# A change to a kernel

A Trainium2 kernel in raw Bass. Each change is traced through the code before it is run; then its result is given, and at the end why.

## The inputs

From the reference program:

~~~python
D_MODEL = 1024
BATCH = 1
SEQ = 512
DEPTH = 2
CHUNK = 64
N_MIXERS = 2
N_LAYERS_A = (DEPTH + 1) // 2
N_LAYERS_B = DEPTH // 2
EPS = 1e-6
DN_HEADS = 8
DN_DK = 128
DN_DV = 128
DN_CONV = 4
DN_QK = DN_HEADS * DN_DK
DN_V = DN_HEADS * DN_DV
DN_CONV_DIM = 2 * DN_QK + DN_V
DN_IN = DN_CONV_DIM + DN_V + 2 * DN_HEADS
SW_HEADS = 16
SW_KV_HEADS = 4
SW_HEAD_DIM = 64
SW_GROUPS = SW_HEADS // SW_KV_HEADS
SW_WINDOW = 128
SW_WINDOW_CHUNKS = SW_WINDOW // CHUNK
SW_IN = (SW_HEADS + 2 * SW_KV_HEADS) * SW_HEAD_DIM
ROPE_THETA = 10000.0
D_FF = 4 * D_MODEL
PLE_DIM = 256
kernel_name = "hybrid_deltanet_swa_sink_encoder"
_drawn_inputs = setup_inputs
def setup_inputs(seed: int = 0) -> dict:
    key = jax.random.key(seed)
    ks = jax.random.split(key, 24)
    f32 = jnp.float32
    nrm = lambda k, shape, scale: jax.random.normal(k, shape, f32) * scale
    return {
        "x": nrm(ks[0], (BATCH, SEQ, D_MODEL), 1.0),
        "p": nrm(ks[1], (DEPTH, BATCH, SEQ, PLE_DIM), 1.0),
        "positions": jax.random.randint(ks[2], (BATCH, 1), 0, 4096, jnp.int32)
                     + jnp.arange(SEQ, dtype=jnp.int32)[None, :],
        "norm_mix": 1.0 + nrm(ks[3], (DEPTH, D_MODEL), 0.02),
        "norm_mlp": 1.0 + nrm(ks[4], (DEPTH, D_MODEL), 0.02),
        "norm_ple": 1.0 + nrm(ks[5], (DEPTH, D_MODEL), 0.02),
        "norm_final": 1.0 + nrm(ks[6], (D_MODEL,), 0.02),
        "dn_w_in": nrm(ks[7], (N_LAYERS_A, D_MODEL, DN_IN), D_MODEL ** -0.5),
        "dn_conv_w": nrm(ks[8], (N_LAYERS_A, DN_CONV, DN_CONV_DIM), DN_CONV ** -0.5),
        "dn_a_log": jnp.log(jax.random.uniform(ks[9], (N_LAYERS_A, DN_HEADS), f32, 1.0, 16.0)),
        "dn_dt_bias": 1.0 + nrm(ks[10], (N_LAYERS_A, DN_HEADS), 0.1),
        "dn_norm_w": 1.0 + nrm(ks[11], (N_LAYERS_A, DN_DV), 0.02),
        "dn_w_out": nrm(ks[12], (N_LAYERS_A, DN_V, D_MODEL), DN_V ** -0.5),
        "sw_w_in": nrm(ks[13], (N_LAYERS_B, D_MODEL, SW_IN), D_MODEL ** -0.5),
        "sw_b_in": nrm(ks[14], (N_LAYERS_B, SW_IN), 0.02),
        "sw_sinks": nrm(ks[15], (N_LAYERS_B, SW_HEADS), 0.5),
        "sw_w_out": nrm(ks[16], (N_LAYERS_B, SW_HEADS * SW_HEAD_DIM, D_MODEL), (SW_HEADS * SW_HEAD_DIM) ** -0.5),
        "sw_b_out": nrm(ks[17], (N_LAYERS_B, D_MODEL), 0.02),
        "mlp_w_up": nrm(ks[18], (DEPTH, D_MODEL, D_FF), D_MODEL ** -0.5),
        "mlp_w_down": nrm(ks[19], (DEPTH, D_FF, D_MODEL), D_FF ** -0.5),
        "ple_w_proj": nrm(ks[20], (DEPTH, PLE_DIM, D_MODEL), PLE_DIM ** -0.5),
        "ple_w_gate": nrm(ks[21], (DEPTH, D_MODEL, D_MODEL), D_MODEL ** -0.5),
    }
def setup_inputs(seed=0):
    import zlib
    import numpy as np
    out = dict(_drawn_inputs(seed))
    spreads = {}
    factors = {'norm_mix': 3.163,
     'norm_mlp': 2.704,
     'norm_ple': 64.0,
     'norm_final': 7.349,
     'dn_dt_bias': 43.844,
     'dn_norm_w': 5.718,
     'sw_b_in': 13.629,
     'sw_sinks': 64.0,
     'sw_b_out': 39.712,
     'dn_a_log': 5.94}
    for name, (base, spread) in spreads.items():
        noise = np.random.default_rng([zlib.crc32(name.encode()), seed]).standard_normal(out[name].shape)
        drawn = base * np.exp(spread * noise) if base else spread * noise
        out[name] = __import__('jax').numpy.asarray(drawn.astype(out[name].dtype))
    for name, factor in factors.items():
        out[name] = (out[name] * factor).astype(out[name].dtype)
    return out
~~~

## The kernel

This version passes the check below. Parts that the changes do not touch are left out, as marked.

~~~python
import math
from contextlib import ExitStack
import numpy as np
import concourse.bass as bass
from concourse import mybir
F32 = mybir.dt.float32
F32R = mybir.dt.float32r
I32 = mybir.dt.int32
ALU = mybir.AluOpType
ACT = mybir.ActivationFunctionType
AX = mybir.AxisListType.X
P = 128
D = 1024
S = 512
KT = D // P
NT = S // P
CH = 64
EPS = 1e-6
HEADS_A = 8
CONV = 4
GATE_COLS = 2 * HEADS_A
EARLY = HEADS_A - 2
HD = 64
KVH = 4
GRP = 4
HALF = HD // 2
# ... lines 27 to 32 left out
SCALE = HD ** -0.5
TWO_PI = (6.28125, 0.0019350051879882812, 3.019916050561733e-07)
def hybrid_trunk(nc, x, p, positions, norm_mix, norm_mlp, norm_ple, norm_final,
# ... lines 36 to 39 left out
    with ctx:
        def sb(name, shape, dt=F32):
            return ctx.enter_context(nc.sbuf_tensor(name, shape, dt))
        def sem(name):
            return ctx.enter_context(nc.semaphore(name))
# ... lines 45 to 49 left out
        psum = ctx.enter_context(nc.psum_tensor("psum", [P, 8, S], F32))
        bank = [psum[:, i, :] for i in range(8)]
        ropeC, ropeS = sb("ropeC", [P, S]), sb("ropeS", [P, S])
        ident = sb("ident", [P, P])
# ... lines 54 to 60 left out
        def rng(i):
            return slice(i * P, (i + 1) * P)
# ... lines 63 to 72 left out
        def load_square(sp, n, view):
            s = n % 2
            dst = wRaw[:, s, :].rearrange("p (k n) -> p k n", k=KT)
# ... lines 76 to 115 left out
        def product(o, wh, wl, xh, xl, first, last):
            nc.tensor.matmul(o, wh, xh, start=first, stop=False)
            nc.tensor.matmul(o, wl, xh, start=False, stop=False)
            return nc.tensor.matmul(o, wh, xl, start=False, stop=last)
# ... lines 120 to 124 left out
        sinks = sb("sinks", [P, KVH, GRP])
# ... lines 126 to 128 left out
        def sbd(name, shape, dt=F32):
            return dn_mem.enter_context(nc.sbuf_tensor(name, shape, dt))
# ... lines 131 to 161 left out
        def consts_sp(sp):
# ... lines 163 to 176 left out
            for j in range(GRP):
                for f in range(2):
                    src = sw_b_in[0, 0:D].rearrange("(g j f i) -> j f g i", g=KVH, j=GRP, f=2)[j:j + 1, f]
                    sp.dma_start(rowsB[R_BQ + 2 * j + f:R_BQ + 2 * j + f + 1, :].rearrange("o (g i) -> o g i", g=KVH), src).then_inc(late_in, 16)
            for f in range(2):
                src = sw_b_in[0, D:D + KVH * HD].rearrange("(o g f i) -> o f g i", o=1, g=KVH, f=2)[:, f]
# ... lines 183 to 238 left out
        def consts_pool(pool):
            g = nc.gpsimd
            def keep(view, base, pattern, cm):
                g.affine_select(out=view, in_=view, compare_op=ALU.is_ge, fill=0.0, base=base,
                                pattern=pattern, channel_multiplier=cm)
                pool.drain()
# ... lines 245 to 313 left out
        def first_tr_act(act):
            act.wait_ge(cols_done, 1)
            nc.scalar.copy(colsA[:], bank[4][:, 0:R_NORMW + 1]).then_inc(cols_ok, 1)
            act.drain()
            for k in range(KT):
                act.wait_ge(x_tr, KT + k + 1)
                nc.scalar.activation(aH[:, k, :], bank[XB[k % 4]], ACT.Copy, scale=gains[:, 0, k:k + 1]).then_inc(x_hi, 1)
# ... lines 321 to 324 left out
        def first_tr_dve(dve):
            dve.wait_ge(cols_ok, 1)
            for k in range(KT):
                dve.wait_ge(x_hi, k + 1)
                nc.vector.scalar_tensor_tensor(out=aL[:, k, :], in0=bank[XB[k % 4]], scalar=gains[:, 0, k:k + 1],
                                               in1=aH[:, k, :].bitcast(F32), op0=ALU.mult, op1=ALU.subtract).then_inc(x_lo, 1)
# ... lines 331 to 344 left out
        def gates_act(act):
            act.wait_ge(const_in, N_CONST)
            nc.scalar.copy(gwH[:], gw[:]).then_inc(gw_hi, 1)
        def gates_act2(act):
            act.wait_ge(gateT_done, 1)
            nc.scalar.copy(kHatT[0:GATE_COLS, :], bank[4][0:GATE_COLS, :]).then_inc(gateT_ok, 1)
            prep_hi(act, 1, 1)
            act.wait_ge(cols_done, 2)
            nc.scalar.copy(colsB[:], bank[7][:, 0:R_BK + 2]).then_inc(cols_ok, 1)
# ... lines 354 to 360 left out
            nc.scalar.activation(gt[:, 3], gt[:, 3], ACT.Tanh, scale=0.5).then_inc(gate_e, 1)
        def gates_act3(act):
            act.wait_ge(gate_cum, 1)
            nc.scalar.activation(gate[:, :, EG_:EL_ + 1, :].rearrange("p h q t -> p q h t"), cums, ACT.Exp).then_inc(gate_e, 1)
        def gates_dve(dve):
            v = nc.vector
            dve.wait_ge(gw_hi, 1)
            v.tensor_tensor(gwL[:], gw[:], gwH[:].bitcast(F32), ALU.subtract).then_inc(gw_lo, 1)
        def gates_dve2(dve):
# ... lines 370 to 372 left out
            v.tensor_tensor(gt[:, 0], logits[:, :, HEADS_A:].rearrange("p t h -> p h t"),
                            dtB[:].unsqueeze(2).to_broadcast([P, HEADS_A, NT]), ALU.add).then_inc(gate_v, 1)
# ... lines 375 to 405 left out
        def gates_pe2(pe):
            pe.wait_ge(rope_ok, 1)
            pe.wait_ge(late_in, N_LATE)
            nc.tensor.transpose(bank[7][:, 0:P], rowsB[:], ident[:]).then_inc(cols_done, 1)
# ... lines 410 to 446 left out
        NL = len(LEVELS)
# ... lines 448 to 498 left out
        def load_dn(sp, h, j):
            for i in range(2):
                dst = wRaw[:, j, i * D:(i + 1) * D].rearrange("p (k n) -> p k n", k=KT)
                sp.dma_start(dst, dn_in_v[:, :, bass.ds(h * P + (2 * j + i) * D, P)]).then_inc(panel_in[j], PANEL_INC // 2)
# ... lines 503 to 507 left out
        def dn_out_sp(sp):
            for m in range(4):
                n = N_DNOUT + m
                sp.wait_ge(panel_lo, n - 1)
                dst = wRaw[:, n % 2, 0:EARLY * 256].rearrange("p (k n) -> p k n", k=EARLY)
                v = dn_w_out[0][0:EARLY * P, 256 * m:256 * m + 256].rearrange("(k p) n -> p k n", p=P)
                for q in range(2):
                    ks = slice(q * EARLY // 2, (q + 1) * EARLY // 2)
                    sp.dma_start(dst[:, ks, :], v[:, ks, :]).then_inc(panel_in[n % 2], PANEL_INC // 2)
# ... lines 517 to 562 left out
        def taps_act(act, h, b, first=False):
# ... lines 564 to 566 left out
            for c in range(CONV):
                last = nc.scalar.activation(taps[:, c, c:S], bank[b % 2][:, 0:S - c], ACT.Copy,
                                            scale=convW[:, CONV - 1 - c, bass.ds(b * HEADS_A + h, 1)])
# ... lines 570 to 577 left out
        def tanh_act(act, h, b):
# ... lines 579 to 581 left out
            nc.scalar.activation(tanhT, taps[:, 0, :], ACT.Tanh, scale=0.5).then_inc(tanh_ok, 1)
# ... lines 583 to 595 left out
        def z_act(act, h):
            act.wait_ge(tile_done, 4 * h + 4)
            act.wait_ge(feat_ok, 4 * h + 2)
            nc.scalar.activation(tanhT, bank[1], ACT.Tanh, scale=0.5).then_inc(tanh_ok, 1)
# ... lines 600 to 612 left out
        def dn_step_pe(pe, b, a, p, s, out0=None):
# ... lines 614 to 622 left out
            a_ = 1 - s
            def walk(n):
# ... lines 625 to 630 left out
                nc.tensor.matmul(bank[BW][:, P:2 * P], qF[s][:, rng(n)], state[:], start=True, stop=True).then_inc(ws_done, 1)
# ... lines 632 to 660 left out
            def decay():
                pe.wait_ge(gA_ok, a + 1)
                per_tile(lambda t: nc.tensor.matmul(bank[BY][:, rng(t)], gA[:, t, :], maskIncl[:], start=True, stop=True)).then_inc(dec_done, 1)
# ... lines 664 to 670 left out
            def keys_tr():
                pe.wait_ge(dec_ok, a + 1)
                per_tile(lambda t: nc.tensor.transpose(bank[BY][:, rng(t)], kF[a_][:, rng(t)], ident[:])).then_inc(ktr_done, 1)
            def base_tr():
                pe.wait_ge(x1_ok, a + 1)
                per_tile(lambda t: nc.tensor.transpose(bank[BZ][:, rng(t)], invT[:, t, :], ident[:])).then_inc(xtr_done, 1)
# ... lines 677 to 692 left out
            def inv_tr(i):
# ... lines 694 to 696 left out
                per_tile(lambda t: nc.tensor.transpose(bank[BZ][:, rng(t)], inv[:, t, :], ident[:])).then_inc(xtr_done, 1)
            def values_tr():
                pe.wait_ge(feat_ok, 4 * a + 4)
                per_tile(lambda t: nc.tensor.transpose(bank[BZ][:, rng(t)], vF[:, rng(t)], ident[:])).then_inc(vtr_done, 1)
            def out_tr():
# ... lines 702 to 704 left out
                per_tile(lambda t: nc.tensor.transpose(bank[BS][:, rng(t)], oTok[:, t, :], ident[:])).then_inc(otr_done, 1)
# ... lines 706 to 759 left out
        def dn_step_act(act, b, a, p, s, n):
            c_ = nc.scalar
            def q_part(n):
# ... lines 763 to 765 left out
                c_.activation(oTok[:, n, :], bank[BW][:, P:2 * P], ACT.Copy, scale=hc[:, s, EG_, n:n + 1]).then_inc(oq_ok, 1)
            def tail(part):
# ... lines 768 to 772 left out
                else:
                    act.wait_ge(y_ok, b + 1)
                    c_.copy(bH[:, b, :], yF[:]).then_inc(yh_ok, 1)
            def inverse(i):
                act.wait_ge(xtr_done, (NL + 1) * a + i + 1)
                dst = inv if i == 0 else solT[1 - s] if i == NL else invT
                c_.copy(dst, t4(bank[BZ])).then_inc(xtr_ok, 1)
# ... lines 780 to 787 left out
            c_.activation(decT, t4(bank[BY]), ACT.Exp).then_inc(dec_ok, 1)
# ... lines 789 to 814 left out
        def dn_step_dve(dve, b, a, p, s, n, reused):
            v = nc.vector
            tt, stt = v.tensor_tensor, v.scalar_tensor_tensor
            a_ = 1 - s
# ... lines 819 to 829 left out
            def advance(n):
# ... lines 831 to 842 left out
                else:
                    dve.wait_ge(oq_ok, 3 * b + n)
                    tt(oTok[:, n, :], oTok[:, n, :], bank[BO][:, P:2 * P], ALU.add).then_inc(o_ok, 1)
            def tail(part):
# ... lines 847 to 856 left out
                elif part == 1:
# ... lines 858 to 861 left out
                    tt(oTok[:], oTok[:], bc(os4[:, 3, :]), ALU.mult).then_inc(on_ok, 1)
# ... lines 863 to 865 left out
                else:
                    dve.wait_ge(yh_ok, b + 1)
                    tt(bL[:, b, :], yF[:], bH[:, b, :].bitcast(F32), ALU.subtract).then_inc(yl_ok, 1)
            def masked(i):
                dve.wait_ge(t_done, NL * a + i + 1)
                tt(tMask, t4(bank[BY]), bm(maskLev[:, i, :]), ALU.mult).then_inc(t_ok, 1)
            def grown(i):
                dve.wait_ge(p_done, NL * a + i + 1)
                tt(inv, inv, t4(bank[BX]), ALU.subtract).then_inc(x_ok, 1)
# ... lines 875 to 898 left out
            tt(cK[:, a_, :], kc[:, 0, :], hc[:, a_, B_, :], ALU.mult).then_inc(c_ok, 1)
# ... lines 900 to 911 left out
            tt(invT, bm(ident[:]), invT, ALU.subtract).then_inc(x1_ok, 1)
            advance(1)
            dve.wait_ge(ktr_done, a + 1)
            tt(kDec[a_], t4(bank[BY]), bc(hc[:, a_, ED_, :]), ALU.mult).then_inc(kd_ok, 1)
# ... lines 916 to 922 left out
            tt(attT[a_], t4(bank[BX]), decM, ALU.mult).then_inc(att_ok, 1)
# ... lines 924 to 934 left out
            for i in range(1, NL):
# ... lines 936 to 946 left out
                if i == VTR:
                    dve.wait_ge(vtr_done, a + 1)
                    dve.wait_ge(vs_ok, a + 1)
                    tt(vSc[:, a_], t4(bank[BZ]), bc(kc[:, 1, :]), ALU.mult).then_inc(vs_tok, 1)
# ... lines 951 to 1035 left out
        acc = sb("acc", [P, KT, S])
        pleT = sb("pleT", [P, KT, S])
        mlp_mem = ExitStack()
        mlp_mem.__enter__()
        def sbm(name, shape, dt=F32):
            return mlp_mem.enter_context(nc.sbuf_tensor(name, shape, dt))
# ... lines 1042 to 1050 left out
        next_lo = sem("next_lo")
# ... lines 1052 to 1072 left out
        def next_act(act, u, m):
# ... lines 1074 to 1076 left out
            if NEXT[u] is None:
                nc.scalar.activation(sqT[:, m % 2, :], hT[:, m, :], ACT.Square).then_inc(sq_done, 1)
                nc.scalar.activation(acc[:, m, :], hT[:, m, :], ACT.Copy, scale=gains[:, u + 1, m:m + 1]).then_inc(next_hi, 1)
                return
            nc.scalar.activation(NEXT[u][0][:, m, :], hT[:, m, :], ACT.Copy, scale=gains[:, u + 1, m:m + 1]).then_inc(next_hi, 1)
            nc.scalar.activation(sqT[:, m % 2, :], hT[:, m, :], ACT.Square).then_inc(sq_done, 1)
        def next_dve(dve, u, m):
# ... lines 1084 to 1086 left out
            nc.vector.scalar_tensor_tensor(out=NEXT[u][1][:, m, :], in0=hT[:, m, :], scalar=gains[:, u + 1, m:m + 1],
                                           in1=NEXT[u][0][:, m, :].bitcast(F32), op0=ALU.mult, op1=ALU.subtract).then_inc(next_lo, 1)
# ... lines 1089 to 1105 left out
        def norm_dve(dve, u):
# ... lines 1107 to 1115 left out
            nc.vector.tensor_tensor(diag[:], ident[:].unsqueeze(1).to_broadcast([P, NT, P]),
                                    rCol.unsqueeze(2).to_broadcast([P, NT, P]), ALU.mult).then_inc(n_diag, 1)
# ... lines 1118 to 1120 left out
        def norm_act(act, u):
            act.wait_ge(n_bc, u + 1)
            nc.scalar.copy(rBC[:], bank[7]).then_inc(n_ok, 1)
# ... lines 1124 to 1153 left out
        def dn_last_pe(pe):
            pe.wait_ge(panel_lo, N_DNLAST + 1)
            s = N_DNLAST % 2
            def part(m, k):
# ... lines 1158 to 1161 left out
            for m in range(4):
                part(m, 0)
            pe.wait_ge(yl_ok, EARLY + 2)
            for m in range(4):
                part(m, 1).then_inc(tile_done, 1)
            for m in range(4, KT):
                pe.wait_ge(res_ok, m - 3)
                part(m, 0)
                part(m, 1).then_inc(tile_done, 1)
# ... lines 1171 to 1184 left out
        def up_pe(pe, i, g, n0, u, X, Y, first):
            for m in range(KT):
# ... lines 1187 to 1192 left out
                for k in range(KT):
                    if m == 0 and first:
                        pe.wait_ge(next_lo, 8 * u - 8 + k + 1)
                    c = panel_tile(s, k, m % 2)
                    last = product(bank[m % 2], wH[:, s, c], wL[:, s, c], X[0][:, k, :], X[1][:, k, :], k == 0, k == KT - 1)
                last.then_inc(tile_done, 1)
        def down_pe(pe, i, g, n0, u, Y):
            for m in range(KT):
# ... lines 1201 to 1206 left out
                for k in range(KT):
# ... lines 1208 to 1210 left out
                    last = product(bank[4 + m % 2], wH[:, s, c], wL[:, s, c], Y[0][:, k, :], Y[1][:, k, :], k == 0, k == KT - 1)
# ... lines 1212 to 1228 left out
        def up_dve(dve, i, g, n0, Y, extra):
            for m in range(KT):
# ... lines 1231 to 1236 left out
                nc.vector.tensor_tensor(Y[1][:, m, :], hid2[:, m % 2, :], Y[0][:, m, :].bitcast(F32), ALU.subtract).then_inc(hid_lo, 1)
        def down_dve(dve, i, g, n0, u, last, extra):
            for m in range(KT):
# ... lines 1240 to 1242 left out
                nc.vector.tensor_tensor(acc[:, m, :], bank[4 + m % 2], acc[:, m, :], ALU.add).then_inc(down_read, 1)
                if last:
                    dve.drain()
                    nc.vector.tensor_tensor(acc[:, m, :], acc[:, m, :], rSq[:], ALU.mult)
                    dve.drain()
                    nc.vector.tensor_tensor(hT[:, m, :], acc[:, m, :], hT[:, m, :], ALU.add).then_inc(res_ok, 1)
# ... lines 1249 to 1253 left out
        def mlp_pool(pool, i, u):
            nc.gpsimd.memset(acc[:], 0.0).then_inc(acc_zero, 1)
# ... lines 1256 to 1294 left out
        def mlp_sp(sp, i, n0):
            up, down = mlp_w_up[i], mlp_w_down[i]
            with sp.Fori(0, GROUPS) as g:
# ... lines 1298 to 1304 left out
                for j in range(4):
                    n = n0 + 8 * g + 4 + j
                    sp.wait_ge(panel_lo, n - 1)
                    for q in range(2):
                        v = down[bass.ds(g * D + q * S, S), 256 * j:256 * j + 256].rearrange("(k p) n -> p k n", p=P)
# ... lines 1310 to 1313 left out
        def ple_in_pe(pe, i):
            pe.wait_ge(p_in, 16 * (i + 1))
            for c in range(2):
                for t in range(NT):
                    last = nc.tensor.transpose(bank[2 + c][:, rng(t)], pTok[:, t, rng(c)], ident[:])
                last.then_inc(ptr_done, 1)
        def ple_in_act(act, i):
            for c in range(2):
                act.wait_ge(ptr_done, 2 * i + c + 1)
                nc.scalar.copy(pH[:, c, :], bank[2 + c]).then_inc(p_hi, 1)
        def ple_in_dve(dve, i):
            for c in range(2):
                dve.wait_ge(p_hi, 2 * i + c + 1)
                nc.vector.tensor_tensor(pL[:, c, :], bank[2 + c], pH[:, c, :].bitcast(F32), ALU.subtract).then_inc(p_lo, 1)
        def ple_pe(pe, i, n0, u, X):
            pe.wait_ge(panel_lo, n0 + 1)
            pe.wait_ge(p_lo, 2 * i + 2)
            for m in range(KT):
                if m >= 4:
                    pe.wait_ge(ple_ok, 8 * i + m - 3)
                for k in range(2):
                    c = slice(k * D + m * P, k * D + m * P + P)
                    last = product(bank[m % 4], wH[:, n0 % 2, c], wL[:, n0 % 2, c], pH[:, k, :], pL[:, k, :], k == 0, k == 1)
                last.then_inc(tile_done, 1)
            norm_pe_sum(pe, u - 1)
            for m in range(KT):
# ... lines 1340 to 1344 left out
                for k in range(KT):
                    if m == 0:
                        pe.wait_ge(next_lo, 8 * u - 8 + k + 1)
                    c = panel_tile(0, k, m % 2)
                    last = product(bank[4 + m % 2], wH[:, n % 2, c], wL[:, n % 2, c], X[0][:, k, :], X[1][:, k, :], k == 0, k == KT - 1)
# ... lines 1350 to 1352 left out
        def ple_act(act, i, n0, u):
            for m in range(KT):
# ... lines 1355 to 1357 left out
                nc.scalar.copy(pleT[:, m, :], bank[m % 4]).then_inc(ple_ok, 1)
            norm_act(act, u - 1)
            for m in range(KT):
# ... lines 1361 to 1363 left out
                nc.scalar.activation(gB2[:, m % 2, :], gA2[:, m % 2, :], ACT.Tanh, scale=0.5).then_inc(gate_th, 1)
# ... lines 1365 to 1367 left out
        def ple_dve(dve, i, n0, u):
            prep_lo(dve, n0 + 1, (n0 + 1) % 2)
            norm_dve(dve, u - 1)
            def finish(m):
                dve.wait_ge(gate_th, 8 * i + m + 1)
                dve.wait_ge(ple_ok, 8 * i + m + 1)
                nc.vector.scalar_tensor_tensor(out=pleT[:, m, :], in0=gB2[:, m % 2, :], scalar=1.0, in1=pleT[:, m, :],
                                               op0=ALU.add, op1=ALU.mult)
                dve.drain()
                nc.vector.scalar_tensor_tensor(out=hT[:, m, :], in0=pleT[:, m, :], scalar=0.5, in1=hT[:, m, :],
# ... lines 1378 to 1384 left out
                nc.vector.tensor_tensor(gA2[:, m % 2, :], bank[4 + m % 2], rBC[:], ALU.mult).then_inc(gate_in, 1)
                finish(m)
                if m:
                    next_dve(dve, u, m - 1)
            next_dve(dve, u, KT - 1)
        def ple_sp(sp, i, n0):
            v = ple_w_proj[i].rearrange("(k p) n -> p k n", p=P)
            dst = wRaw[:, n0 % 2, :].rearrange("p (k n) -> p k n", k=2)
            sp.wait_ge(panel_lo, n0 - 1)
            for q in range(2):
                sp.dma_start(dst[:, q, :], v[:, q, :]).then_inc(panel_in[n0 % 2], PANEL_INC // 2)
            for j in range(4):
                sp.wait_ge(panel_lo, n0 + j)
                load_square(sp, n0 + 1 + j, square_panel(ple_w_gate[i], 0, 256 * j))
# ... lines 1399 to 1415 stand in the diff
        mx_ok = sem("mx_ok")
# ... lines 1417 to 1428 stand in the diff
            v = sw_w_in[0][:, 0:D].rearrange("(k p) (g j c) -> p j g k c", p=P, g=KVH, j=GRP)
            dst = wRaw[:, n % 2, :].rearrange("p (k g c) -> p k g c", k=KT, g=KVH)
            for g in range(KVH):
                sp.dma_start(dst[:, :, g], v[:, j, g]).then_inc(panel_in[n % 2], PANEL_INC // KVH)
        def load_mixer_out(sp, j):
            n = N_SWOUT + j
            dst = wRaw[:, n % 2, :].rearrange("p (a j n) -> p a j n", a=2, j=GRP)
            src = sw_w_out[0][:, 256 * j:256 * j + 256].rearrange("(a r j d) n -> a r d j n", a=2, r=2, j=GRP)
# ... lines 1437 to 1450 stand in the diff
                if 1 <= j <= GRP:
                    load_rotary(sp, j - 1)
# ... lines 1453 to 1465 stand in the diff
        def att_pe(pe, u, X):
            n0 = N_SW
            for j in range(GRP + 1):
                n = n0 + j
                pe.wait_ge(panel_lo, n + 1)
                for f in range(2):
                    if j:
                        pe.wait_ge(qk_t, 2 * j - 1 + f)
                    for k in range(KT):
                        if j == 0 and f == 0:
                            pe.wait_ge(next_lo, 8 * u - 8 + k + 1)
                        wv = [w[:, n % 2, panel_tile(0, k, f)] for w in (wH, wL)]
                        last = product(bank[f], wv[0], wv[1], X[0][:, k, :], X[1][:, k, :], k == 0, k == KT - 1)
                    last.then_inc(tile_done, 1)
                    if j == 0 and f == 0:
                        norm_pe_sum(pe, u - 1)
                if j == 0:
                    norm_pe_bc(pe, u - 1)
            n = n0 + GRP + 1
            pe.wait_ge(panel_lo, n + 1)
            for t in range(NT):
                for k in range(KT):
                    w = [w_[:, n % 2, k * 256:(k + 1) * 256] for w_ in (wH, wL)]
                    o = bank[2 + t // 2][:, (t % 2) * 256:(t % 2) * 256 + 256]
                    nc.tensor.matmul(o, X[0][:, k, rng(t)], w[0], start=(k == 0), stop=False)
                    nc.tensor.matmul(o, X[1][:, k, rng(t)], w[0], start=False, stop=False)
                    last = nc.tensor.matmul(o, X[0][:, k, rng(t)], w[1], start=False, stop=(k == KT - 1))
# ... lines 1493 to 1540 stand in the diff
            values(ATB - 1)
        def att_act(act, u, O):
            n0 = N_SW
            for j in range(GRP + 1):
                prep_hi(act, n0 + j + 1, (n0 + j + 1) % 2)
                if j == 0:
                    norm_act(act, u - 1)
# ... lines 1548 to 1586 stand in the diff
                    prep_hi(act, N_SWOUT, N_SWOUT % 2)
            for i in range(ATB - 2, ATB):
                out_hi(i)
        def att_dve(dve, u, O):
            v = nc.vector
            n0 = N_SW
            tt, st = v.tensor_tensor, v.scalar_tensor_tensor
            for j in range(GRP + 1):
                prep_lo(dve, n0 + j + 1, (n0 + j + 1) % 2)
                if j == 0:
                    norm_dve(dve, u - 1)
                dve.drain()
                if j == 0:
# ... lines 1600 to 1602 left out
                for f, tf in enumerate((t1, t2)):
                    dve.wait_ge(tile_done, tiles_before(n0 + j) + f + 1)
                    tt(tf, bank[f], rBC[:], ALU.mult).then_inc(qk_t, 1)
                dve.drain()
                b1, b2 = colsB[:, r0:r0 + 1], colsB[:, r0 + 1:r0 + 2]
                if j:
                    dve.wait_ge(qk_lo, 2 * j)
                st(out=rot[0], in0=t1, scalar=b1, in1=ropeC[:], op0=ALU.add, op1=ALU.mult)
                st(out=rot[1], in0=t2, scalar=b2, in1=ropeS[:], op0=ALU.add, op1=ALU.mult)
                st(out=rot[2], in0=t2, scalar=b2, in1=ropeC[:], op0=ALU.add, op1=ALU.mult)
                st(out=rot[3], in0=t1, scalar=b1, in1=ropeS[:], op0=ALU.add, op1=ALU.mult)
                dve.drain()
                tt(rot[0], rot[0], rot[1], ALU.subtract).then_inc(qk_r, 1)
                tt(rot[2], rot[2], rot[3], ALU.add).then_inc(qk_r, 1)
# ... lines 1617 to 1624 stand in the diff
                   in1=vBias[:], op0=ALU.mult, op1=ALU.add).then_inc(v_ok, 1)
# ... lines 1626 to 1648 stand in the diff
                mx = mxs[:, i % 2]
                dve.wait_ge(ex_ok, i + 1)
                tt(mx[:, 0, :], mx[:, 4, :], mx[:, 5, :], ALU.add)
# ... lines 1652 to 1663 stand in the diff
                    prep_lo(dve, N_SWOUT, N_SWOUT % 2)
# ... lines 1665 to 1675 stand in the diff
        def final_pe(pe):
            def part(src, i):
                for t in range(NT):
                    last = nc.tensor.matmul(bank[7][:, 3 * t + i:3 * t + i + 1], src[:, rng(t)], ones[:, 0:1], start=True, stop=True)
                return last
            def turn_back(i):
                t, hf = i // 2, i % 2
                if i >= 6:
                    pe.wait_ge(fout_ok[i % 2], 1)
                for k in range(4):
                    last = nc.tensor.transpose(bank[i % 6][:, rng(k)], acc[:, 4 * hf + k, rng(t)], ident[:])
                last.then_inc(ftr_done, 1)
            pe.wait_ge(sq_used, 8 * 5 + 6)
            part(sqSum, 0)
            pe.wait_ge(sq_done, 8 * 5 + 7)
            part(sqT[:, 0, :], 1)
            pe.wait_ge(sq_done, 8 * 5 + 8)
            part(sqT[:, 1, :], 2).then_inc(n_sum, 1)
# ... lines 1694 to 1696 left out
        def final_act(act):
            act.wait_ge(n_r, 6)
            for i in range(0, 2 * NT, 2):
                act.wait_ge(ftr_done, i + 1)
                nc.scalar.activation(pleT[:, i, :], bank[i % 6], ACT.Copy, scale=rCol[:, i // 2:i // 2 + 1]).then_inc(fout_ok[0], 1)
        def final_dve(dve):
            for i in range(1, 2 * NT, 2):
                dve.wait_ge(ftr_done, i + 1)
                nc.vector.tensor_scalar(pleT[:, i, :], bank[i % 6], rCol[:, i // 2:i // 2 + 1], None, ALU.mult).then_inc(fout_ok[1], 1)
        def final_sp(sp):
            for i in range(2 * NT):
                t, hf = i // 2, i % 2
                sp.wait_ge(fout_ok[hf], t + 1)
                sp.dma_start(out_v[t * P:(t + 1) * P, hf * S:(hf + 1) * S], pleT[:, i, :]).then_inc(out_done, 16)
# ... lines 1711 to 1779 left out
        def _(pe):
# ... lines 1781 to 1788 left out
            out_pe(pe, N_SWOUT, 3, X_A, lambda e, k: e.wait_ge(o_lo, 2 * NT))
# ... lines 1790 to 1795 left out
def kernel(**inputs):
# ... lines 1797 to 1806 left out
    args.append(nc.dram_tensor("out_0", (1, S, D), F32, kind="ExternalOutput").ap())
# ... lines 1808 to 1810 left out
~~~

## The check

Each version is built for the chip and then run in the instruction-level simulator with its race detector on. The run must end, and the outputs must be finite and agree with the reference within bounds. A version can fail by a data race, a semaphore race, a deadlock, NaN or inf, wrong values, a read of memory that it has not written, or a refusal by the build. The simulator fills memory that was never written with NaN and refuses most reads of bytes that still belong to an earlier tile. The race detector takes semaphore waits and drains, with what follows from them, as order. Queue order serves between TensorE's matmuls and transposes, except in the row-tile case below; on another engine it does not order a compute instruction's write after an earlier compute instruction's read, whatever the distance. It also counts as data races, when nothing orders them, two engines on one PSUM bank and 32-partition quadrant, reads included; two matmuls from different row tiles of one tiling mode into one bank and quadrant; and two Pool instructions in which different Q7 cores both read or both write the same 16 partitions, the cores being counted from each operand's start partition. A wait on an engine's compute instruction covers its earlier compute instructions. Most reads of SBUF or PSUM bytes last written under another tensor's name are refused, padding included.

## Change 1, to the kernel above

~~~diff
--- before.py
+++ after.py
@@ -1399,17 +1399,20 @@
         mlp_mem.close()
         qkHi, qkLo = [[a[:, 2 * i:2 * i + 2, :] for i in range(4)] for a in (aH, aL)]
         qS = sb("qS", [P, GRP, 2, 2, S], F32R)
-        kS = sb("kS", [P, 2, 2, S], F32R)
+        kS = sb("kS", [P, 4 * S + 2 * P], F32R)
+        sinks2 = sb("sinks2", [P, KVH, 2, 2])
         vT = pleT[:, 0:2, :].rearrange("p a b -> p (a b)").rearrange("p (t c) -> p t c", t=NT)
-        probs = [acc[:, 2 * i:2 * i + 2, :].rearrange("p a b -> p (a b)").rearrange("p (j k) -> p j k", j=GRP) for i in range(2)]
-        probsT = [acc[:, 4 + 2 * i:6 + 2 * i, :] for i in range(2)]
+        vMix = pleT[:, 2:4, :].rearrange("p a b -> p (a b)").rearrange("p (t c) -> p t c", t=NT)
+        probs = [acc[:, i, :].rearrange("p (e k) -> p e k", e=GRP) for i in range(2)]
+        probsT = [acc[:, 4 + i, :] for i in range(2)]
         t1, t2, rot = pleT[:, 2, :], pleT[:, 3, :], [pleT[:, 4 + i, :] for i in range(4)]
         mxs = sqSum[:, 0:12 * GRP].rearrange("p (s a j) -> p s a j", s=2, a=6)
         qk_t = sem("qk_t")
         qk_r = sem("qk_r")
         qk_hi = sem("qk_hi")
         qk_lo = sem("qk_lo")
-        qk_moved = [sem("qk_moved0"), sem("qk_moved1")]
+        hi_moved = [sem("hi_moved0"), sem("hi_moved1")]
+        lo_moved = [sem("lo_moved0"), sem("lo_moved1")]
         v_ok = sem("v_ok")
         sc_done = sem("sc_done")
         sc_read = sem("sc_read")
@@ -1417,12 +1420,11 @@
         ex_ok = sem("ex_ok")
         pr_ok = sem("pr_ok")
         ptr2_done = sem("ptr2_done")
-        pt_ok = sem("pt_ok")
-        pt_ok2 = sem("pt_ok2")
+        pt_ok = [sem("pt_ok0"), sem("pt_ok1")]
+        vm_ok = sem("vm_ok")
         pv_done = sem("pv_done")
         o_hi = sem("o_hi")
         o_lo = sem("o_lo")
-        pz_ok = sem("pz_ok")
         ATB = NT * KVH
         def load_rotary(sp, j):
             n = N_SW + 1 + j
@@ -1437,14 +1439,19 @@
             for a in range(2):
                 for r in range(2):
                     sp.dma_start(dst[r * HD:(r + 1) * HD, a], src[a, r]).then_inc(panel_in[n % 2], PANEL_INC // 4)
-        def stack(sp, j, f):
-            sp.wait_ge(qk_lo, 2 * j + f + 1)
-            for i, part in enumerate((qkHi, qkLo)):
-                for g in range(KVH):
-                    src = part[j % 4][g * HALF:(g + 1) * HALF, f, :].bitcast(F32)
-                    r = (g // 2) * HD + f * HALF
-                    dst = qS[r:r + HALF, j - 1, g % 2, i, :] if j else kS[r:r + HALF, g % 2, i, :]
-                    sp.dma_start(dst.bitcast(F32), src).then_inc(qk_moved[f], 16)
+        def stack(queue, j, f, i):
+            ready, part, moved = ((qk_hi, qkHi, hi_moved), (qk_lo, qkLo, lo_moved))[i]
+            queue.wait_ge(ready, 2 * j + f + 1)
+            for g in range(KVH):
+                src = part[j % 4][g * HALF:(g + 1) * HALF, f, :].bitcast(F32)
+                r = (g // 2) * HD + f * HALF
+                if j:
+                    queue.dma_start(qS[r:r + HALF, j - 1, g % 2, i, :].bitcast(F32), src).then_inc(moved[f], 16)
+                    continue
+                c0 = (2 * (g % 2) + i) * S
+                for odd in range(2):
+                    dst = kS[r:r + HALF, c0 + odd * S // 2:c0 + (odd + 1) * S // 2].rearrange("p (m c) -> p m c", c=CH)
+                    queue.dma_start(dst.bitcast(F32), src.rearrange("p (m o c) -> p m o c", o=2, c=CH)[:, :, odd]).then_inc(moved[f], 16)
         def att_sp(sp):
             for j in range(GRP + 2):
                 sp.wait_ge(panel_lo, N_SW + j - 1)
@@ -1453,13 +1460,13 @@
                 else:
                     load_square(sp, N_SW + j, square_panel(sw_w_in[0], 0, D + (256 if j else 0)))
                 if j in (2, 3):
-                    stack(sp, 0, j - 2)
+                    stack(sp, 0, j - 2, 0)
                 elif j >= 4:
                     for f in range(2):
-                        stack(sp, j - 3, f)
+                        stack(sp, j - 3, f, 0)
             for j in range(3, GRP + 1):
                 for f in range(2):
-                    stack(sp, j, f)
+                    stack(sp, j, f, 0)
             for j in range(4):
                 sp.wait_ge(panel_lo, N_SWOUT + j - 1)
                 load_mixer_out(sp, j)
@@ -1493,48 +1500,49 @@
                 if t % 2:
                     last.then_inc(tile_done, 1)
             for f in range(2):
-                pe.wait_ge(qk_moved[f], 16 * 8 * (GRP + 1))
+                pe.wait_ge(hi_moved[f], 16 * KVH * (GRP + 2))
+                pe.wait_ge(lo_moved[f], 16 * KVH * (GRP + 2))
             pe.wait_ge(v_ok, NT)
             def scores(i):
                 t, g = i // KVH, i % KVH
-                if i >= 2:
-                    pe.wait_ge(sc_read, i - 1)
-                for j in range(GRP):
-                    c0, k0 = (0, (t - 1) * P) if t else (P, 0)
-                    o = psum[:, 2 * (i % 2) + j // 2, (j % 2) * 256 + c0:(j % 2) * 256 + 256]
-                    rows = slice((g // 2) * HD, (g // 2 + 1) * HD)
-                    q = [qS[rows, j, g % 2, part, rng(t)] for part in range(2)]
-                    k = [kS[rows, g % 2, part, k0:(t + 1) * P] for part in range(2)]
-                    last = product(o, q[0], q[1], k[0], k[1], True, True)
+                if i >= 4:
+                    pe.wait_ge(sc_read, i - 3)
+                rows = slice((g // 2) * HD, (g // 2 + 1) * HD)
+                for c in range(2):
+                    apart = S // 2 if c else S // 2 - CH
+                    nk = 2 if c or t else 1
+                    for jp in range(2):
+                        o = bank[i % 4][:, (2 * c + jp) * P:(2 * c + jp) * P + nk * CH].rearrange("p (a k) -> p a k", a=nk)
+                        q = [qS[rows, 2 * jp:2 * jp + 2, g % 2, part, (2 * t + c) * CH:(2 * t + c + 1) * CH] for part in range(2)]
+                        k = [kS[rows, (2 * (g % 2) + part) * S + t * CH:(2 * (g % 2) + part) * S + t * CH + 2 * apart]
+                             .rearrange("p (a k) -> p a k", a=2)[:, 0:nk, 0:CH] for part in range(2)]
+                        last = product(o, q[0], q[1], k[0], k[1], True, True)
                 last.then_inc(sc_done, 1)
-            scores(0)
             def values(i):
                 t, g = i // KVH, i % KVH
-                pe.wait_ge(pt_ok2, i + 1)
-                if t:
-                    pe.wait_ge(pt_ok, i - KVH + 1)
+                pe.wait_ge(pt_ok[i % 2], i // 2 + 1)
                 if g % 2 == 0 and i >= 4:
                     pe.wait_ge(o_lo, i // 2 - 1)
                 o = bank[6 + i // 2 % 2][(g % 2) * HD:(g % 2 + 1) * HD]
+                d = slice(g * HD, (g + 1) * HD)
                 if t:
-                    nc.tensor.matmul(o, vT[:, t - 1, g * HD:(g + 1) * HD], probsT[i % 2][:, 0, :], start=True, stop=False)
-                nc.tensor.matmul(o, vT[:, t, g * HD:(g + 1) * HD], probsT[i % 2][:, 1, :], start=(t == 0), stop=True).then_inc(pv_done, 1)
+                    pe.wait_ge(vm_ok, t)
+                    nc.tensor.matmul(o[:, 0:2 * P], vMix[:, t, d], probsT[i % 2][:, 0:2 * P], start=True, stop=True)
+                else:
+                    nc.tensor.matmul(o[:, 0:2 * P], vT[0:CH, 0, d], probsT[i % 2][0:CH, 0:2 * P], start=True, stop=True)
+                nc.tensor.matmul(o[:, 2 * P:4 * P], vT[:, t, d], probsT[i % 2][:, 2 * P:4 * P], start=True, stop=True).then_inc(pv_done, 1)
+            scores(0)
             scores(1)
             for i in range(ATB):
-                t, g = i // KVH, i % KVH
+                t = i // KVH
                 if i + 2 < ATB:
                     scores(i + 2)
                 pe.wait_ge(pr_ok, i + 1)
-                if t:
-                    if i > KVH:
-                        pe.wait_ge(pt_ok, i - KVH)
-                    for j in range(GRP):
-                        last = nc.tensor.transpose(bank[4][:, rng(j)], probs[i % 2][:, j, rng(0)], ident[:])
-                    last.then_inc(ptr2_done, 1)
-                if i:
-                    pe.wait_ge(pt_ok2, i)
-                for j in range(GRP):
-                    last = nc.tensor.transpose(bank[5][:, rng(j)], probs[i % 2][:, j, rng(1)], ident[:])
+                if i >= 2:
+                    pe.wait_ge(pt_ok[i % 2], i // 2)
+                for e in range(GRP):
+                    nk = P if t or e >= 2 else CH
+                    last = nc.tensor.transpose(bank[4 + i % 2][0:nk, rng(e)], probs[i % 2][:, e, 0:nk], ident[:])
                 last.then_inc(ptr2_done, 1)
                 if i:
                     values(i - 1)
@@ -1548,39 +1556,42 @@
                 for f in range(2):
                     act.wait_ge(qk_r, 2 * j + f + 1)
                     if j >= 4:
-                        act.wait_ge(qk_moved[f], 16 * 8 * (j - 3))
+                        act.wait_ge(hi_moved[f], 16 * KVH * 2)
                     nc.scalar.copy(qkHi[j % 4][:, f, :], rot[2 * f]).then_inc(qk_hi, 1)
+                for f in range(2):
+                    stack(act, j, f, 1)
             a_ = nc.scalar
             def exps(i):
                 t, mx = i // KVH, mxs[:, i % 2]
                 act.wait_ge(mx_ok, i + 1)
                 if i >= 2:
-                    act.wait_ge(ptr2_done, (i - 1) + max(0, i - 1 - KVH))
-                elif i == 0:
-                    act.wait_ge(pz_ok, 1)
-                for j in range(GRP):
-                    src = psum[:, 2 * (i % 2) + j // 2, (j % 2) * 256:(j % 2) * 256 + 256]
-                    for a in range(2):
-                        rows = slice(a * CH, (a + 1) * CH)
-                        ks = slice(P if t == 0 and a == 0 else CH + a * CH, 3 * CH + a * CH)
-                        last = a_.activation(probs[i % 2][rows, j, ks], src[rows, ks], ACT.Exp, bias=mx[rows, 3, j:j + 1],
-                                             scale=SCALE, accum_out=mx[rows, 4, j:j + 1])
+                    act.wait_ge(ptr2_done, i - 1)
+                for e in range(GRP):
+                    nk = P if t or e >= 2 else CH
+                    last = a_.activation(probs[i % 2][:, e, 0:nk], bank[i % 4][:, e * P:e * P + nk], ACT.Exp, bias=mx[:, 3, e:e + 1],
+                                         scale=SCALE, accum_out=mx[:, 4, e:e + 1])
                 last.then_inc(sc_read, 1)
                 a_.activation(mx[:, 5, :], mx[:, 2, :], ACT.Exp).then_inc(ex_ok, 1)
+            def keep(i):
+                act.wait_ge(ptr2_done, i + 1)
+                if i < KVH:
+                    a_.copy(probsT[i % 2][0:CH, 0:2 * P], bank[4 + i % 2][0:CH, 0:2 * P])
+                    a_.copy(probsT[i % 2][:, 2 * P:], bank[4 + i % 2][:, 2 * P:]).then_inc(pt_ok[0], 1)
+                else:
+                    a_.copy(probsT[i % 2], bank[4 + i % 2]).then_inc(pt_ok[0], 1)
             def out_hi(i):
                 t, g = i // KVH, i % KVH
                 if g % 2:
                     act.wait_ge(pv_done, i + 1)
                     a = g // 2
-                    a_.copy(O[0][:, GRP * a:GRP * a + GRP, rng(t)], bank[6 + i // 2 % 2].rearrange("p (j q) -> p j q", j=GRP)).then_inc(o_hi, 1)
+                    a_.copy(O[0][:, GRP * a:GRP * a + GRP, rng(t)].rearrange("p j (c q) -> p j c q", c=2),
+                            bank[6 + i // 2 % 2].rearrange("p (c j q) -> p j c q", c=2, j=GRP)).then_inc(o_hi, 1)
             exps(0)
             for i in range(ATB):
-                t = i // KVH
                 if i + 1 < ATB:
                     exps(i + 1)
-                if t:
-                    act.wait_ge(ptr2_done, i + 1 + i - KVH)
-                    a_.copy(probsT[i % 2][:, 0, :], bank[4]).then_inc(pt_ok, 1)
+                if i % 2 == 0:
+                    keep(i)
                 if i >= 2:
                     out_hi(i - 2)
                 if i == KVH:
@@ -1617,8 +1628,12 @@
                 for f in range(2):
                     dve.wait_ge(qk_hi, 2 * j + f + 1)
                     if j >= 4:
-                        dve.wait_ge(qk_moved[f], 16 * 8 * (j - 3))
+                        dve.wait_ge(lo_moved[f], 16 * KVH * 2)
                     tt(qkLo[j % 4][:, f, :], rot[2 * f], qkHi[j % 4][:, f, :].bitcast(F32), ALU.subtract).then_inc(qk_lo, 1)
+            for a in range(2):
+                rows = slice(a * CH, (a + 1) * CH)
+                for c in range(2):
+                    v.tensor_copy(sinks2[rows, :, c, :], sinks[rows].rearrange("p g (b r) -> p g b r", r=2)[:, :, :, a])
             for t in range(NT):
                 dve.wait_ge(tile_done, tiles_before(n0 + GRP + 1) + t // 2 + 1)
                 st(out=vT[:, t, :], in0=bank[2 + t // 2][:, (t % 2) * 256:(t % 2) * 256 + 256], scalar=rCol[:, t:t + 1],
@@ -1626,23 +1641,24 @@
             def maxima(i):
                 t, g, mx = i // KVH, i % KVH, mxs[:, i % 2]
                 dve.wait_ge(sc_done, i + 1)
-                src = psum[:, 2 * (i % 2):2 * (i % 2) + 2, :].rearrange("p b (j k) -> p (b j) k", j=2)
-                for a in range(2):
-                    rows = slice(a * CH, (a + 1) * CH)
-                    ks = slice(P if t == 0 and a == 0 else CH + a * CH, 3 * CH + a * CH)
-                    v.tensor_reduce(mx[rows, 0, :], src[rows, :, ks], AX, ALU.max)
+                src = bank[i % 4].rearrange("p (e k) -> p e k", e=GRP)
+                if t:
+                    v.tensor_reduce(mx[:, 0, :], src, AX, ALU.max)
+                else:
+                    v.tensor_reduce(mx[:, 0, 0:2], src[:, 0:2, 0:CH], AX, ALU.max)
+                    v.tensor_reduce(mx[:, 0, 2:4], src[:, 2:4], AX, ALU.max)
                 dve.drain()
-                st(out=mx[:, 1, :], in0=mx[:, 0, :], scalar=SCALE, in1=sinks[:, g, :], op0=ALU.mult, op1=ALU.max)
+                st(out=mx[:, 1, :], in0=mx[:, 0, :], scalar=SCALE, in1=sinks2[:, g].rearrange("p c b -> p (c b)"), op0=ALU.mult, op1=ALU.max)
                 dve.drain()
-                tt(mx[:, 2, :], sinks[:, g, :], mx[:, 1, :], ALU.subtract)
+                tt(mx[:, 2, :], sinks2[:, g].rearrange("p c b -> p (c b)"), mx[:, 1, :], ALU.subtract)
                 v.tensor_scalar(mx[:, 3, :], mx[:, 1, :], -1.0, None, ALU.mult).then_inc(mx_ok, 1)
             def out_lo(i):
                 t, g = i // KVH, i % KVH
                 if g % 2:
                     a = g // 2
                     dve.wait_ge(o_hi, i // 2 + 1)
-                    tt(O[1][:, GRP * a:GRP * a + GRP, rng(t)], bank[6 + i // 2 % 2].rearrange("p (j q) -> p j q", j=GRP),
-                       O[0][:, GRP * a:GRP * a + GRP, rng(t)].bitcast(F32), ALU.subtract).then_inc(o_lo, 1)
+                    hi, lo = (o[:, GRP * a:GRP * a + GRP, rng(t)].rearrange("p j (c q) -> p j c q", c=2) for o in O)
+                    tt(lo, bank[6 + i // 2 % 2].rearrange("p (c j q) -> p j c q", c=2, j=GRP), hi.bitcast(F32), ALU.subtract).then_inc(o_lo, 1)
             maxima(0)
             maxima(1)
             for i in range(ATB):
@@ -1652,12 +1668,21 @@
                 dve.drain()
                 v.reciprocal(mx[:, 1, :], mx[:, 0, :])
                 dve.drain()
-                tt(probs[i % 2], probs[i % 2], mx[:, 1, :].unsqueeze(2).to_broadcast([P, GRP, 256]), ALU.mult).then_inc(pr_ok, 1)
+                if i < KVH:
+                    tt(probs[i % 2][:, 0:2, 0:CH], probs[i % 2][:, 0:2, 0:CH], mx[:, 1, 0:2].unsqueeze(2).to_broadcast([P, 2, CH]), ALU.mult)
+                    tt(probs[i % 2][:, 2:4], probs[i % 2][:, 2:4], mx[:, 1, 2:4].unsqueeze(2).to_broadcast([P, 2, P]), ALU.mult).then_inc(pr_ok, 1)
+                else:
+                    tt(probs[i % 2], probs[i % 2], mx[:, 1, :].unsqueeze(2).to_broadcast([P, GRP, P]), ALU.mult).then_inc(pr_ok, 1)
                 if i + 2 < ATB:
                     dve.drain()
                     maxima(i + 2)
-                dve.wait_ge(ptr2_done, i + 1 + max(0, i + 1 - KVH))
-                v.tensor_copy(probsT[i % 2][:, 1, :], bank[5]).then_inc(pt_ok2, 1)
+                if i % 2:
+                    dve.wait_ge(ptr2_done, i + 1)
+                    if i < KVH:
+                        v.tensor_copy(probsT[1][0:CH, 0:2 * P], bank[5][0:CH, 0:2 * P])
+                        v.tensor_copy(probsT[1][:, 2 * P:], bank[5][:, 2 * P:]).then_inc(pt_ok[1], 1)
+                    else:
+                        v.tensor_copy(probsT[1], bank[5]).then_inc(pt_ok[1], 1)
                 if i >= 2:
                     out_lo(i - 2)
                 if i == KVH:
@@ -1665,11 +1690,10 @@
             for i in range(ATB - 2, ATB):
                 out_lo(i)
         def att_pool(pool):
-            pool.wait_ge(next_lo, 24)
-            for i in range(2):
-                nc.gpsimd.memset(probs[i], 0.0)
-            pool.drain()
-            pool.sem_inc(pz_ok, 1)
+            for t in range(1, NT):
+                pool.wait_ge(v_ok, t + 1)
+                nc.gpsimd.tensor_copy(vMix[0:CH, t, :], vT[0:CH, t, :])
+                nc.gpsimd.tensor_copy(vMix[CH:P, t, :], vT[CH:P, t - 1, :]).then_inc(vm_ok, 1)
         out_v = out[0]
         ftr_done = sem("ftr_done")
         fout_ok = [sem("fout_ok0"), sem("fout_ok1")]
~~~

### Trace

1. Hunks in order.
 - Buffers: kS widens to `4 * S + 2 * P`. sinks2 is new. vMix is a view of pleT slabs 2:4. probs moves to acc slabs 0,1 and probsT to acc slabs 4,5.
 - Semaphores: qk_moved splits into hi_moved and lo_moved, pt_ok becomes a pair, vm_ok is added, pz_ok and pt_ok2 go.
 - stack takes a queue and a part, and kS stores even chunks, then odd chunks.
 - att_sp moves only the hi part.
 - att_pe: scores go to bank i%4 with two heads per stationary operand, transposes to bank 4+i%2, values in two halves.
 - att_act: issues lo moves; exps covers whole rows; keep is new; out_hi is reordered.
 - att_dve: sinks2 copies, maxima, normalisation, odd probsT copies, out_lo.
 - att_pool: vMix copies replace the memsets.

2. Does the key slice name the right chunks in bounds? Even chunk m sits at m·64 and odd chunk m at 256+m·64.
 - At t=2, c=0: start 128, apart 192, second run at 320 = 256+64, which is chunk 3; the first is chunk 4. The former mask gave query chunk 4 the keys 3 and 4.
 - c=1: apart 256 gives chunks 4 and 5.
 - At t=0, c=0: nk=1, chunk 0 only.
 - Last block at t=3, c=1: slice 1536+192 to 2240, below 2304. Only `0:CH` of each half is read, ending at 2048, so the unwritten tail is never read.

3. Which head lands where? The stationary `qS[rows, 2*jp:2*jp+2, ...]` is [64, 2, 64], 128 columns, so partition half r holds head 2jp+r. Columns are e=2c+jp. sinks2 puts `(b r)` index a into rows a, giving head 2b+a at column 2c+b. These match. The sinks load precedes late_in, which PE waited for before tile_done reached DVE. The drain before `st` orders the sinks2 copies.

4. Values: for c=0 the probs rows after transposing are chunk 2t, then 2t-1. vMix has `vT[0:CH, t]`, chunk 2t, then `vT[CH:P, t-1]`, chunk 2t-1. For c=1, vT[t] holds 2t, 2t+1. Output column = c·256 + j·64 + q, which `p (c j q) -> p j c q` reads into O viewed `p j c q`. Shapes are [128,4,2,64] on both sides. At t=0 only rows 0:CH are transposed, copied and multiplied for columns 0:256, with K=64, so no stale rows enter.

5. DMA counts. Stack 0 does 4 groups × 2 parities = 8 moves per f, 128; stacks 1..4 add 64 each, 384 total. PE waits 16·4·6 = 384 on both sets. SP issues stack 0 at j=2,3, then 1 at j=4, 2 at j=5, 3 and 4 afterwards; ACT issues all five in its loop.
 Could the reuse wait of 128 at j=4 be met by other increments? Later stacks use the same semaphore, so on hardware a mixture can fill the count; the Trainium skill warns of in-flight DMAs sharing one. Formerly, the threshold was also 8 moves' worth with stack 2 able to be in flight from the same queue, and that version passes the detector. Each new semaphore still has one issuing queue (SP for hi, ACT for lo) and a threshold at an exact stack boundary. The split adds no second increment source. A small doubt remains, since the detector's DMA rule is not printed.

6. Do ACT's lo moves deadlock? At j ACT waits qk_lo 2j+1. DVE produces it after qk_hi, which ACT incremented for both f beforehand. DVE j also needs prep_hi(n0+j+1), at the top of ACT's same iteration. SP j=2 needs qk_hi 1 from iteration 0, whose next panel was loaded at SP j=1; j=4 needs iteration 1, whose panel N_SW+2 was loaded at j=2. No cycle.

7. PSUM banks. scores(i) uses bank i%4 = g. It waits sc_read i-3, i.e. exps(i-4) done, and that followed maxima through mx_ok. Bank g always sees one row tile: rows 0 for g 0,1 and rows 64 for g 2,3. Each three-matmul group finishes before the next start in the bank, and data stays when bits clear, per the Trainium skill on PSUM. V banks 2,3 are closed by v_ok NT. In banks 6,7, K=64 at t=0 and K=128 are different modes, and all K=64 writes start at row 0.

8. probsT. Transposes(2) wait pt_ok[0] ≥ 1 from keep(0); transposes(3) wait pt_ok[1] ≥ 1 from DVE trip 1; at i=15 the threshold is 7, from DVE trips 1..13. keep(i) overwriting probsT needs values(i-2) finished: PE issues it before transposes(i), and ptr2_done i+1 covers it. values(i) waits i//2+1: 1,1,2,2,...,8,8, each met by one engine's own increments.

9. probs. exps(2) waits ptr2_done 1; exps(15) waits 14, transposes(13) done. Removing the zeroing matters only if masked columns are read: transposes, maxima and normalisation read only 0:CH for e<2 at t=0. mx slot reuse: exps(i+1) follows maxima(i+1), issued after DVE read slot i-1.

10. Progress through the loop: values(4), in PE trip 5, waits o_lo 1 from out_lo(1) in DVE trip 3. That needs out_hi(1) in ACT trip 3 and pv_done 2 from PE trip 2. DVE trip 3 waits ptr2_done 4, whose pr_ok 4 it gave earlier. At the end, scores and exps stop at 15 and both out calls finish after the loop.

11. Pool: vMix overlaps t1,t2. v_ok comes from DVE after its last reads, with drains between. The two copies touch partitions 0:64 and 64:128, each with the same cores on every t. vm_ok t covers both. Operands are SBUF, legal. PE waits vm_ok t before reading. Waits guarding the later acc memset are left out; the diff leaves them as they are.

12. Space: kS grows 1024 bytes and sinks2 adds 64 per partition; the total cannot be formed. Stationary and moving views have two free dims, outputs at most 128 columns for scores and 256 for values, all within one bank.

13. Nothing found breaks order, layout or counts. The riskiest new access is PE reading vMix in what was t1/t2, closed by `pe.wait_ge(vm_ok, t)` with Pool's `pool.wait_ge(v_ok, t + 1)`. The forecast is a pass, with leftover doubt on the shared move semaphores.

Verdict before the run: it passes the check (chance of passing: 84 in 100).

### Result

The version was refused by the build.

~~~text
AssertionError: matmul: the stationary operand (lhsT) lowers to [[8192, 64], [2048, 2], [1, 64]], which must be a [K, M] pattern with exactly one free dimension (got 3 dims including the partition dim); slice or rearrange lhsT so its free dims merge (the compiler back end: "RHS AP can only have one free dimension")
  line 1812, in _: att_pe(pe, 3, X_B)
  line 1534, in att_pe: scores(0)
  line 1519, in scores: last = product(o, q[0], q[1], k[0], k[1], True, True)
  line 117, in product: nc.tensor.matmul(o, wh, xh, start=first, stop=False)
~~~

## Trying a fix

The build refuses the stationary operand of the first `product` in `scores(0)`. In its pattern, 8192 is the row of `qS` (4·2·2·512 elements), with 64 partitions; `[2048, 2]` steps between heads 2jp and 2jp+1, and `[1, 64]` is one query chunk. Head step 2048 is not chunk length 64, so the two free dims cannot merge. The change set this off by slicing `2 * jp:2 * jp + 2` in `q`; step 12 of the trace wrongly allowed two dims. A repair that keeps two heads per stationary operand needs a layout in which its free dims merge into one, as they do with both heads' chunks adjacent in memory. Laying `qS` out by head pair, with chunks alternating between heads, keeps two heads per stationary operand; only its declaration, move destination and slice change. The other printed stationary operands of the attention, such as `vMix[:, t, d]`, have one free dimension.

~~~diff
--- before.py
+++ after.py
@@ -1399,5 +1399,5 @@
         mlp_mem.close()
         qkHi, qkLo = [[a[:, 2 * i:2 * i + 2, :] for i in range(4)] for a in (aH, aL)]
-        qS = sb("qS", [P, GRP, 2, 2, S], F32R)
+        qS = sb("qS", [P, GRP // 2, 2, 2, 2 * S], F32R)
         kS = sb("kS", [P, 4 * S + 2 * P], F32R)
         sinks2 = sb("sinks2", [P, KVH, 2, 2])
@@ -1447,5 +1447,7 @@
                 r = (g // 2) * HD + f * HALF
                 if j:
-                    queue.dma_start(qS[r:r + HALF, j - 1, g % 2, i, :].bitcast(F32), src).then_inc(moved[f], 16)
+                    pair = qS[r:r + HALF, (j - 1) // 2, g % 2, i, :].rearrange("p (m o c) -> p m o c", o=2, c=CH)
+                    dst = pair[:, :, (j - 1) % 2]
+                    queue.dma_start(dst.bitcast(F32), src.rearrange("p (m c) -> p m c", c=CH)).then_inc(moved[f], 16)
                     continue
                 c0 = (2 * (g % 2) + i) * S
@@ -1514,5 +1516,5 @@
                     for jp in range(2):
                         o = bank[i % 4][:, (2 * c + jp) * P:(2 * c + jp) * P + nk * CH].rearrange("p (a k) -> p a k", a=nk)
-                        q = [qS[rows, 2 * jp:2 * jp + 2, g % 2, part, (2 * t + c) * CH:(2 * t + c + 1) * CH] for part in range(2)]
+                        q = [qS[rows, jp, g % 2, part, (2 * t + c) * P:(2 * t + c + 1) * P] for part in range(2)]
                         k = [kS[rows, (2 * (g % 2) + part) * S + t * CH:(2 * (g % 2) + part) * S + t * CH + 2 * apart]
                              .rearrange("p (a k) -> p a k", a=2)[:, 0:nk, 0:CH] for part in range(2)]
~~~

Each stationary slice is now 128 adjacent columns, head 2jp and then 2jp+1, the order that `sinks2` and the values expect. `qS` keeps 8192 elements per partition, and each move still gives one increment, so the count of 384 stands. Moves now write eight runs of 64. Remaining risks are a build rule on the moving operand's two free dims, a left-out use of `qS`, and the move semaphores; a pass is more likely than not. Chance of passing: 77 in 100.

The patched version failed with a semaphore race.

~~~text
SemaphoreRace: DVE (I-3997) waits for semaphore $211 lo_moved0 >= 128, which can be met by Activation (I-2001) (incremented it to 16), Activation (I-2002) (incremented it to 32), Activation (I-2003) (incremented it to 48), Activation (I-2004) (incremented it to 64), Activation (I-2005) (incremented it to 80), Activation (I-2006) (incremented it to 96), Activation (I-2007) (incremented it to 112), Activation (I-2008) (incremented it to 128) and also by Activation (I-2045) (incremented it to 208), Activation (I-2046) (incremented it to 224), Activation (I-2047) (incremented it to 240), Activation (I-2048) (incremented it to 256), Activation (I-2063) (incremented it to 272), Activation (I-2064) (incremented it to 288), Activation (I-2065) (incremented it to 304), Activation (I-2066) (incremented it to 320): on hardware the wait may pass after either.
~~~

### A second try, on top of the first

The first fault is gone: the build accepts `qS`, and a race that it hid now shows. I-3997 is DVE's `dve.wait_ge(lo_moved[f], 16 * KVH * 2)`, f = 0. Stack 0 raises `lo_moved0` to 128, stack 1 to 192, stack 2 to 256 and stack 3 to 320. So 2045 to 2048 and 2063 to 2066 belong to stacks 2 and 3, and their eight increments alone make 128. `stack(act, j, f, 1)` issues them in trips 2 and 3, ordered neither after DVE's wait of trip 4 nor after stack 0's increments. The new ACT-queue moves set this off, the doubt of step 5. The reuse wait must count a closed set: index 0 takes stack 0 alone (16 moves, 256), index 1 the rest (32 moves, 512), needing no new semaphore. The hi moves get the same cure.

~~~diff
--- before.py
+++ after.py
@@ -1449,10 +1449,10 @@
                     pair = qS[r:r + HALF, (j - 1) // 2, g % 2, i, :].rearrange("p (m o c) -> p m o c", o=2, c=CH)
                     dst = pair[:, :, (j - 1) % 2]
-                    queue.dma_start(dst.bitcast(F32), src.rearrange("p (m c) -> p m c", c=CH)).then_inc(moved[f], 16)
+                    queue.dma_start(dst.bitcast(F32), src.rearrange("p (m c) -> p m c", c=CH)).then_inc(moved[1], 16)
                     continue
                 c0 = (2 * (g % 2) + i) * S
                 for odd in range(2):
                     dst = kS[r:r + HALF, c0 + odd * S // 2:c0 + (odd + 1) * S // 2].rearrange("p (m c) -> p m c", c=CH)
-                    queue.dma_start(dst.bitcast(F32), src.rearrange("p (m o c) -> p m o c", o=2, c=CH)[:, :, odd]).then_inc(moved[f], 16)
+                    queue.dma_start(dst.bitcast(F32), src.rearrange("p (m o c) -> p m o c", o=2, c=CH)[:, :, odd]).then_inc(moved[0], 16)
         def att_sp(sp):
             for j in range(GRP + 2):
@@ -1503,6 +1503,6 @@
                     last.then_inc(tile_done, 1)
             for f in range(2):
-                pe.wait_ge(hi_moved[f], 16 * KVH * (GRP + 2))
-                pe.wait_ge(lo_moved[f], 16 * KVH * (GRP + 2))
+                pe.wait_ge(hi_moved[f], 16 * KVH * 2 * (GRP if f else 2))
+                pe.wait_ge(lo_moved[f], 16 * KVH * 2 * (GRP if f else 2))
             pe.wait_ge(v_ok, NT)
             def scores(i):
@@ -1559,5 +1559,5 @@
                     act.wait_ge(qk_r, 2 * j + f + 1)
                     if j >= 4:
-                        act.wait_ge(hi_moved[f], 16 * KVH * 2)
+                        act.wait_ge(hi_moved[0], 16 * KVH * 4)
                     nc.scalar.copy(qkHi[j % 4][:, f, :], rot[2 * f]).then_inc(qk_hi, 1)
                 for f in range(2):
@@ -1631,5 +1631,5 @@
                     dve.wait_ge(qk_hi, 2 * j + f + 1)
                     if j >= 4:
-                        dve.wait_ge(lo_moved[f], 16 * KVH * 2)
+                        dve.wait_ge(lo_moved[0], 16 * KVH * 4)
                     tt(qkLo[j % 4][:, f, :], rot[2 * f], qkHi[j % 4][:, f, :].bitcast(F32), ALU.subtract).then_inc(qk_lo, 1)
             for a in range(2):
~~~

Every wait on the move semaphores now asks for all the increments its semaphore ever gets, 256 or 512, so no other increment can stand in. The f = 0 reuse also waits for the f = 1 moves of stack 0; SP issues the hi ones in its trip 3 and ACT the lo ones in trip 0, before trip 4 needs them, so no cycle appears. A later fault in the scores or values may still be hidden, but a pass is likelier. Chance of passing: 77 in 100.

The patched version passed the check.

The run confirms both repairs together for the check; the patched version was not run on a chip. The patch cures the race: each wait now counts every increment of its semaphore. The f = 0 reuse now also waits for stack 0's f = 1 moves, an order that it does not need. No run reported a race on the hi moves or tried their edit alone, so its need is not proven. Separate semaphores for stack 0, still split by f, would not have added that order.

## Why change 1 failed

The message gives the first rule: a stationary operand is a [K, M] pattern with exactly one free dimension. Before the change lhsT was `qS[rows, j, g % 2, part, rng(t)]`, already one run with step 1. The moving `k` keeps two free dims in the patched version, which passes, so the refusal concerned lhsT alone.

The second fault falls under the rule for a wait for at least a count. An increment that the wait did not count is safe when it is ordered after the wait, or after the increments that the wait counted. Ordered after neither, it may stand in for one of them, as those of stacks 2 and 3 can here. The Trainium skill's DMA page warns of the same for DMAs in flight that share one semaphore: on hardware the wait can pass before the awaited bytes have landed, so `qkLo` could be overwritten while stack 0 still reads it.

On a chip. The build refuses this version, so no program exists and nothing reaches a chip.

The trace in hindsight. Step 12 went wrong: "Stationary and moving views have two free dims". It recorded the very property that the build refuses and took it as legal for both operands, checking only column counts and banks. Step 3 also wrote the stationary as "[64, 2, 64], 128 columns", without asking for the step between the two heads. The old code used a single run, which made the two-dim lhsT new and due its own test.

Step 5 raised the right question and then let it go, because the older version had passed. Its comfort, one issuing queue and "a threshold at an exact stack boundary", does not close a wait: later moves from the same queue may raise the count too. The run of the first try reported this on the lo moves. A wait is closed when the order of every later increment is shown, or when the awaited moves have a semaphore whose whole total the wait asks for.

To carry over. When a change packs several heads or blocks into one matmul's stationary operand, write out its [step, count] pairs from the tensor's declared shape and check that the free dims merge into one. A moving operand accepted with two free dims shows nothing about lhsT. Where a wait asks for part of a semaphore's total, show that each later increment is ordered after the wait or after the increments it counts.
